# A change to a kernel

A Trainium2 kernel in raw Bass for eight cores. Each change is traced through the code before it is run; then its result is given, and at the end why.

## The inputs

From the reference program:

~~~python
D_MODEL = 1024
BATCH = 32
SEQ = 256
DEPTH = 2
DEC_BATCH = 8
DEC_SEQ = 4096
PAST_LEN = 256
GRID_W = 64
N_EVEN = (DEPTH + 1) // 2
N_ODD = DEPTH // 2
EPS = 1e-6
MLA_HEADS = 4
Q_LORA = 256
KV_LORA = 128
QK_NOPE = 128
QK_ROPE = 64
V_DIM = 128
MLA_WIDTH = MLA_HEADS * V_DIM
ROPE_THETA = 10000.0
Q_BLOCK = 128
POOL_WINDOWS = (2, 4, 8, 16)
POOL_GROUP = 128
POOL_WIDTH = len(POOL_WINDOWS) * POOL_GROUP
MIX_WIDTH_AB = MLA_WIDTH + POOL_WIDTH
SPLITS_AB = (Q_LORA, Q_LORA + KV_LORA, Q_LORA + KV_LORA + QK_ROPE,
             Q_LORA + KV_LORA + QK_ROPE + MLA_WIDTH,
             Q_LORA + KV_LORA + QK_ROPE + MLA_WIDTH + POOL_WIDTH)
IN_AB = Q_LORA + KV_LORA + QK_ROPE + MLA_WIDTH + 2 * POOL_WIDTH
CHUNK = 128
SGU_GROUPS = 4
C_WIDTH = D_MODEL
SGU_GROUP_DIM = C_WIDTH // SGU_GROUPS
IN_C = 3 * C_WIDTH
def setup_inputs(seed: int = 0) -> dict:
    key = jax.random.key(seed)
    ks = jax.random.split(key, 32)
    f32 = jnp.float32
    def nrm(k, shape, s=1.0):
        return jax.random.normal(k, shape, f32) * s
    def gain(k, shape):
        return 1.0 + 0.02 * jax.random.normal(k, shape, f32)
    D = D_MODEL
    return {
        "x_prompt": nrm(ks[0], (BATCH, SEQ, D)),
        "x_sample": nrm(ks[1], (DEC_BATCH, DEC_SEQ, D)),
        "cache_ckv": nrm(ks[2], (DEC_BATCH, N_EVEN, PAST_LEN, KV_LORA)),
        "cache_kpe": nrm(ks[3], (DEC_BATCH, N_EVEN, PAST_LEN, QK_ROPE)),
        "c": nrm(ks[4], (DEC_BATCH, D)),
        "c_ctx": nrm(ks[5], (D,)),
        "w_ada": nrm(ks[6], (DEPTH, D, 3 * D), 0.5 * D ** -0.5),
        "b_ada": nrm(ks[7], (DEPTH, 3 * D), 0.01),
        "norm_pre": gain(ks[8], (DEPTH, D)),
        "norm_post": gain(ks[9], (DEPTH, D)),
        "w_in_ap": nrm(ks[10], (N_EVEN, D, IN_AB), D ** -0.5),
        "q_norm": gain(ks[11], (N_EVEN, Q_LORA)),
        "w_uq": nrm(ks[12], (N_EVEN, Q_LORA, MLA_HEADS * (QK_NOPE + QK_ROPE)), Q_LORA ** -0.5),
        "kv_norm": gain(ks[13], (N_EVEN, KV_LORA)),
        "w_ukv": nrm(ks[14], (N_EVEN, KV_LORA, MLA_HEADS * (QK_NOPE + V_DIM)), KV_LORA ** -0.5),
        "w_pool": nrm(ks[15], (N_EVEN, len(POOL_WINDOWS), POOL_GROUP, POOL_GROUP), POOL_GROUP ** -0.5),
        "pool_scale": gain(ks[16], (N_EVEN, POOL_WIDTH)),
        "w_out_ap": nrm(ks[17], (N_EVEN, MIX_WIDTH_AB, D), MIX_WIDTH_AB ** -0.5),
        "w_in_c": nrm(ks[18], (N_ODD, D, IN_C), D ** -0.5),
        "sgu_ln_g": gain(ks[19], (N_ODD, C_WIDTH)),
        "sgu_ln_b": nrm(ks[20], (N_ODD, C_WIDTH), 0.01),
        "w_s": nrm(ks[21], (N_ODD, SGU_GROUPS, CHUNK, CHUNK), CHUNK ** -0.5),
        "b_s": gain(ks[22], (N_ODD, SGU_GROUPS, CHUNK)),
        "w_out_c": nrm(ks[23], (N_ODD, C_WIDTH, D), C_WIDTH ** -0.5),
    }
~~~

## The kernel

This version passes the check below. Parts that the changes do not touch are left out, as marked.

~~~python
import math
from contextlib import ExitStack
import numpy as np
import concourse.bass as bass
import concourse.mybir as mybir
from concourse.bass_utils import run_bass_kernel_spmd
F32 = mybir.dt.float32
BF16 = mybir.dt.bfloat16
AF = mybir.ActivationFunctionType
ALU = mybir.AluOpType
D = 1024
NCORES = 8
S_T = 4096
P_SEQ = 4
P_T = 256
PAST = 256
EPS = 1e-6
SM_SCALE = 192.0 ** -0.5
POOL_W = (2, 4, 8, 16)
QL0, KV0, KPE0, GA0, PI0, GB0 = 0, 256, 384, 448, 960, 1472
N_SB = S_T // 512
N_BLOCKS = N_SB + P_SEQ * P_T // 512
N_CACHED = (S_T + PAST) // 128
N_KEYS = N_CACHED + P_SEQ * P_T // 128
ARENA, ARENA_END = 16512, 229344
S_SLOTS = (1, 2)
def block(b):
    sample = b < N_SB
    return dict(b=b, sample=sample, j=0 if sample else 1, key0=4 * b if sample else N_CACHED + 4 * (b - N_SB))
def make_plan():
# ... lines 31 to 34 left out
    def stage(k, adds=None, slot=False, **kw):
        if slot:
            sl = ring[rot[0] % len(ring)]
            rot[0] += 1
            kw.update(sl=sl, sn=n["s%d" % sl])
            adds = dict(adds or {}, **{"s%d" % sl: 1})
        plan.append(dict(n, k=k, **kw))
        for name, by in (adds or {}).items():
            n[name] += by
        return plan[-1]
    def spots(k, last):
        return [(s["sl"], s["sn"] + 1) for s in plan if s["k"] == k][-last:]
    def norm1(b):
        stage("norm1", {"rs": 1, "sq": 4, "xn": 4}, **block(b))
    def norm2(b):
        stage("norm2", {"rs": 1, "sq": 4}, **block(b))
        sq_end[b] = n["sq"]
        if b + 1 < N_BLOCKS:
            stage("load1", sq_end=sq_end[b], **block(b + 1))
    def rows1(b):
        stage("scale1", t_sl=spots("trans1", 2) if b == 2 else (), **block(b))
        if b + 1 < N_BLOCKS:
            stage("loadT", **block(b + 1))
    sq_end = {}
    units = []
    for b in range(N_SB):
        for hp in range(2):
            units.append(dict(block(b), hp=hp, seq=0, steps=N_CACHED))
            if b < 2:
                units.append(dict(block(N_SB + b), hp=0, seq=hp, steps=2))
    flat = [(i, u, jk) for i, u in enumerate(units) for jk in range(u["steps"])]
    def scores(f):
        if f < len(flat):
            i, u, jk = flat[f]
            sl = s_slots[f % 2]
            stage("s", {"s%d" % sl: 1}, f=f, i=i, jk=jk, sl=sl, sn=n["s%d" % sl], first=jk == 0 and u["hp"] == 0 and u["seq"] == 0,
                  hp=u["hp"] if u["sample"] else jk, **{k: u[k] for k in ("b", "sample", "seq", "key0")})
    def trans1(b):
        for p in range(2):
            stage("trans1", {"t": 1}, slot=True, p=p, **block(b))
    def gates1(B):
        for p in range(2):
            stage("gate", {"g": 1}, slot=True, p=p, p_sl=(), **B)
    def pooled(b, u_sl, sb_sl):
        for p in range(2):
            stage("pool", {"p": 1}, slot=True, p=p, u_sl=u_sl[2 * b:2 * b + (3 if b + 1 < N_SB else 2)], g_sl=sb_sl[2 * b:2 * b + 2], **block(b))
    stage("setup")
    rot[0] = 0
    for j in range(2):
        stage("scb", slot=True, c=j)
    norm1(0)
    stage("ada0", slot=True)
    trans1(0)
    stage("ada0b")
    stage("ada0fin", slot=True)
    for sl, v in spots("trans1", 2):
        stage("evac1", sl=sl, sn=v - 1, p=int((sl, v) == spots("trans1", 1)[0]), **block(0))
    u_sl, sb_sl = [], []
    for b in range(N_BLOCKS):
        B = block(b)
        stage("prefetch1", **B)
        if b == 0:
            stage("load1", **block(2))
        t_sl = spots("trans1", 2) if b < 2 else ()
        for p in range(2):
            stage("k", {"rs": 1, "sq": 4, "kd": 1}, slot=True, p=p, t_sl=t_sl, **B)
        if b == 0:
            gates1(B)
            stage("foldq", slot=True)
            for p in range(4):
                stage("foldu", slot=True, p=p)
        for p in range(2):
            stage("u", {"u": 1}, slot=True, p=p, fold_sl=spots("foldu", 4), **B)
        u_sl = spots("u", 2 * N_BLOCKS)
        if b == 0:
            norm1(1)
            stage("loadT", **block(2))
        elif 2 <= b < N_BLOCKS - 1:
            rows1(b + 1)
        if b:
            gates1(B)
        stage("qt", {"qt": 1}, slot=True, **B)
        if b == 1:
            stage("cache", slot=True)
# ... lines 119 to 121 left out
        if b + 2 < N_BLOCKS:
            norm2(b + 2)
        p_sl = spots("pool", 2)
        for p in range(2, 4):
            stage("gate", {"g": 1}, slot=True, p=p, p_sl=spots("pool", 2), **B)
            sb_sl.append(spots("gate", 1)[0])
            if p == 3 and 1 <= b < N_BLOCKS - 1:
                stage("h1", g_sl=spots("gate", 1), **block(b + 1))
        if b == 0:
            trans1(1)
        elif b + 1 == N_BLOCKS:
            s_slots = (rot[0] % 4, (rot[0] + 1) % 4)
# ... lines 134 to 140 left out
        for p in range(3):
            stage("q", {"q": 1}, slot=True, p=p, qt_sl=spots("qt", 1), fold_sl=spots("foldq", 1), **B)
        stage("store1", {"st": 1}, sa_sl=spots("gate", 4)[:2], q_sl=spots("q", 3), p_sl=p_sl, sq_end=sq_end[N_BLOCKS - 1] if b == N_BLOCKS - 2 else 0, **B)
    stage("end1", p_sl=spots("pool", 2), q_sl=spots("q", 3))
    later, early = {}, {}
    def tail(f, queue=later):
        for k, i, u, h, fin in queue.pop(f, []):
            stage(k, {} if k == "on" else {"m": 1}, i=i, h=h, **u)
            if fin:
                stage("store2", {"tail": 1}, **u)
                if u["b"] + 2 < N_SB:
                    stage("load2", **block(u["b"] + 2))
    stage("load2", **block(1))
    n_ada = 0
    for f, (i, u, jk) in enumerate(flat):
# ... lines 156 to 164 left out
        if last:
            stage("o", {"o": 1}, i=i, **u)
            split = u["sample"] and u["b"] < 2
            gap = (3, 4, 5) if split else (5, 7, 9)
            if u["sample"]:
# ... lines 170 to 176 left out
        if f == 20:
            stage("b2", {"m": 1})
        if u["sample"] and jk in (10, 15, 20, 25) and f > 40 and n_ada < 32:
            stage("ada1", {"adad": 2}, i=n_ada)
            n_ada += 1
# ... lines 182 to 184 left out
    def out1(b, t, o_end=0, m_end=0):
        stage("a", {"rs": 1, "sq": 1, "a": 1}, slot=True, t=t, o_end=o_end, m_end=m_end, **block(b))
        return plan[-1]
    def out2(s):
        stage("a2", {"rs": 1, "sq": 1, "a2": 1, "z": 1}, psl=s["sl"], psn=s["sn"], prs=s["rs"], t=s["t"], **block(s["b"]))
        return plan[-1]
    def out3(s):
        stage("a3", {"a3": 1}, prs=s["rs"], t=s["t"], **block(s["b"]))
    def fin1(b, t):
        stage("d", {"rs": 1, "sq": 1, "d": 1}, slot=True, t=t, **block(b))
        return plan[-1]
    def fin2(s, add=True):
        stage("d2", {"d2": 1, "z": 1}, psl=s["sl"], psn=s["sn"], prs=s["rs"], t=s["t"], **block(s["b"]))
        s["z2"] = plan[-1]["z"]
        if add:
            fin3(s)
    def fin3(s):
        stage("d3", {"d3": 1}, z2=s["z2"], t=s["t"], **block(s["b"]))
    def trans3(b):
        for p in range(2):
            stage("trans3", {"h": 1}, slot=True, p=p, **block(b))
    def trans3t(t):
        stage("trans3t", slot=True, t=t, **block(0))
        return [(plan[-1]["sl"], plan[-1]["sn"] + 1)]
    def vals(b, t, t_sl=None):
        stage("v", {"rs": 1, "v": 1}, slot=True, t=t, t_sl=t_sl or spots("trans3", 2), **block(b))
        return plan[-1]
    def vnorm(s):
        stage("vn", {"vn": 1}, prs=s["rs"], t=s["t"], pv=s["v"], **block(s["b"]))
    def ug(b, c):
        stage("ug", {"ug": 1}, slot=True, c=c, **block(b))
    def sv(b, c):
        stage("sv", {"sv": 1}, slot=True, c=c, **block(b))
# ... lines 218 to 307 left out
def build_program():
    nc = bass.Bass("TRN2", target_bir_lowering=False)
    def din(name, shape):
        return nc.dram_tensor(name, list(shape), F32, kind="ExternalInput").ap()
    def dout(name, shape):
        return nc.dram_tensor(name, list(shape), F32, kind="ExternalOutput").ap()
# ... lines 314 to 355 left out
    q_d = nc.dram_tensor("q_d", [N_BLOCKS, 128, 6, 512], BF16, kind="Internal").ap()
    sa_d = nc.dram_tensor("sa_d", [N_BLOCKS, 128, 4, 512], F32, kind="Internal").ap()
    mix_d = nc.dram_tensor("mix_d", [N_BLOCKS, 128, 8, 512], BF16, kind="Internal").ap()
    gp_d = nc.dram_tensor("gp_d", [2, 2, D], F32, kind="Internal").ap()
    rs_d = nc.dram_tensor("rs_d", [N_BLOCKS, 512], F32, kind="Internal").ap()
    sc_d = nc.dram_tensor("sc_d", [2, D], F32, kind="Internal").ap()
    with ExitStack() as es:
        where = [ARENA]
        def at(name, shape, dt):
            size = int(np.prod(shape[1:])) * (4 if dt == F32 else 2)
            t = nc.alloc_sbuf_tensor_at("sb_" + name, list(shape), dt, offset=where[0])
            where[0] += -(-size // 32) * 32
            return t
# ... lines 369 to 383 left out
        Gc = [at("Gc%d" % l, [128, 8, 2], F32) for l in range(2)]
        Sc = [mod0[:, 0], mod1[:, 1]]
# ... lines 386 to 404 left out
        hT = at("hT", [128, 8, 512], BF16)
        W_k = at("W_k", [128, 8, 448], BF16)
# ... lines 407 to 471 left out
        PT = at("PT", [128, 4, D], BF16)
# ... lines 473 to 491 left out
        W_outc = at("W_outc", [128, 8, 1024], BF16)
        assert end1 <= ARENA_END and where[0] <= ARENA_END
        where[0] = early3
        x3a = at("x3a", [128, 4, D], F32)
# ... lines 496 to 511 left out
        m2 = at("m2", [128, 2, 512], F32)
        assert where[0] <= phase1 + 59456
        x3 = [x3a, x3b]
        mix3 = [mix3a, mix3b]
        gateP = [gateP0, gateP1]
        x1n = vn
        z = [z3[:], m2[:].rearrange("p i c -> p (i c)")]
        SL = [es.enter_context(nc.psum_tensor("ps_%d" % i, [128, 1024], F32)) for i in range(4)]
        SLb = [s[:].bitcast(BF16) for s in SL]
        O0, O1 = SL[(S_SLOTS[1] + 1) % 4], SL[(S_SLOTS[1] + 2) % 4]
        O_bank = [O0[:, 0:512], O0[:, 512:1024], O1[:, 0:512]]
        misc = O1[:, 512:1024]
        misc_b = SLb[(S_SLOTS[1] + 2) % 4][:, 1024:2048]
        def sem(name):
            return es.enter_context(nc.semaphore("s_" + name))
        full = [sem("full%d" % i) for i in range(4)]
        free = [sem("free%d" % i) for i in range(4)]
        full_o, free_o, full_m, free_m = sem("full_o"), sem("free_o"), sem("full_m"), sem("free_m")
        cond_in, small_in, pef_in, ident_in, foldq_in, foldu_in = sem("cond_in"), sem("small_in"), sem("pef_in"), sem("ident_in"), sem("foldq_in"), sem("foldu_in")
        wk_in, wga_in, wg_in, cache_in, wuv_in, ws_in = sem("wk_in"), sem("wga_in"), sem("wg_in"), sem("cache_in"), sem("wuv_in"), sem("ws_in")
        bands_in, w_out_in, w_inc_in, w_outc_in = sem("bands_in"), sem("w_out_in"), sem("w_inc_in"), sem("w_outc_in")
        adap_in, adad_in = [sem("adap_in%d" % i) for i in range(4)], [sem("adad_in%d" % i) for i in range(5)]
        ones_ok = sem("ones_ok")
        adap_done, mods_ok, ident2_in = sem("adap_done"), sem("mods_ok"), sem("ident2_in")
        sct_ok, mod0_ok = sem("sct_ok"), sem("mod0_ok")
        x_in = [sem("x_in%d" % i) for i in range(2)]
        xT_in, x1_in = sem("xT_in"), sem("x1_in")
        rs_out, rs_in, xr_ok, hT_ok, hTa_ok = sem("rs_out"), sem("rs_in"), sem("xr_ok"), sem("hT_ok"), sem("hTa_ok")
        ropeT_in, ropeK_in = sem("ropeT_in"), sem("ropeK_in")
        sq_ok, rstd_ok, eps_ok, dve_step = sem("sq_ok"), sem("rstd_ok"), sem("eps_ok"), sem("dve_step")
        xn_ok, kd_ok, q_ok, w_ok = sem("xn_ok"), sem("kd_ok"), sem("q_ok"), sem("w_ok")
        kv_out = sem("kv_out")
        mixp_out = sem("mixp_out")
        qpp_out, qpp_in = sem("qpp_out"), sem("qpp_in")
        sa_out, q_out, mixb_out, mixa_out = ([sem("%s%d" % (s, i)) for i in range(2)] for s in ("sa_out", "q_out", "mixb_out", "mixa_out"))
        q2_in = [sem("q2_in%d" % i) for i in range(2)]
        oln_ok, olT_ok = sem("oln_ok"), sem("olT_ok")
        adas_in = [sem("adas_in%d" % i) for i in range(4)]
        scb_in, sc_out, adad_ok, gp_ok, gp_out = sem("scb_in"), sem("sc_out"), sem("adad_ok"), sem("gp_ok"), sem("gp_out")
        x3_in = [sem("x3_in%d" % i) for i in range(2)]
        mix_in = [sem("mix_in%d" % i) for i in range(2)]
        gp_in = [sem("gp_in%d" % i) for i in range(2)]
        y_out = [sem("y_out%d" % i) for i in range(2)]
        x1_ok, x1n_ok, vg_ok, bn_ok, vn_ok, th_ok, m1_ok, g_ok, y_ok = (
            sem("x1_ok"), sem("x1n_ok"), sem("vg_ok"), sem("bn_ok"), sem("vn_ok"), sem("th_ok"), sem("m1_ok"), sem("g_ok"), sem("y_ok"))
        plan, total = make_plan()
        w_out_v = w_out_ap.rearrange("(k p) n -> p k n", p=128)
        w_inc_v = w_in_c.rearrange("(k p) n -> p k n", p=128)
        w_outc_v = w_out_c.rearrange("(k p) n -> p k n", p=128)
        def rows(b, t0, nt, src, dst=False):
            r0 = b * 512 + t0 * 128 if b < N_SB else (b - N_SB) * 512 + t0 * 128
            ap = (xs if b < N_SB else xp) if src == "x" else (ys if b < N_SB else yp)
            return ap[r0:r0 + nt * 128, :].rearrange("(t p) c -> p t c", p=128)
        def rows4(b):
            r0 = b * 512 if b < N_SB else (b - N_SB) * 512
            return (xs if b < N_SB else xp)[r0:r0 + 512, :].rearrange("(p t) c -> p t c", t=4)
        def cols(b):
            r0 = b * 512 if b < N_SB else (b - N_SB) * 512
            return (xsT if b < N_SB else xpT)[:, r0:r0 + 512].rearrange("(k p) t -> p k t", p=128)
        def key_tile(a, t):
            return (a["key0"] + t) * 128
        def O_acc(n_, width=129):
            return O_bank[n_ // 3][:, (n_ % 3) * 130:(n_ % 3) * 130 + width]
# ... lines 575 to 726 left out
        def tensor_program():
            e = nc.tensor
            def over_k(out, lhs, rhs, last):
                for kk in range(8):
                    ins = e.matmul(out, lhs(kk), rhs(kk), start=kk == 0, stop=kk == 7)
                if last is not None:
                    ins.then_inc(last)
            def modulate(i0, i1):
                for i in range(i0, i1):
                    e.wait_ge(adap_in[i // 2], 16)
                    for c in range(2):
                        ins = e.matmul(SL[2][0:2, c * 512:(c + 1) * 512], scT[:, i, :], ada_p[i // 2][:, i % 2, c * 512:(c + 1) * 512], start=i == 0, stop=i == 7)
                    ins.then_inc(adap_done if i < 7 else full[2])
            def last_product(a, k0, k1):
                for i in range(2):
                    for kk in range(k0, k1):
                        ins = e.matmul(SL[a["sl"]][:, i * 512:(i + 1) * 512], gT[:, kk, a["t"] * 128:(a["t"] + 1) * 128],
                                       W_outc[:, kk, i * 512:(i + 1) * 512], start=kk == 0, stop=kk == 7)
                return ins
            for a in plan:
                k = a["k"]
                if "sl" in a and k not in ("pv", "evac1"):
                    S, Sb, done = SL[a["sl"]], SLb[a["sl"]], full[a["sl"]]
                    if a["sn"]:
                        e.wait_ge(free[a["sl"]], a["sn"])
# ... lines 752 to 772 left out
                            ins = e.matmul(S[:, m * 512 + h * 128: m * 512 + (h + 1) * 128], W_uqT[:, h, m * 128:(m + 1) * 128],
                                           W_ukT[:, h, :], start=True, stop=True)
                    ins.then_inc(done)
                elif k == "foldu":
                    if a["p"] == 0:
                        e.wait_ge(foldu_in, 32)
                    for i in range(2):
                        c0 = (2 * a["p"] + i) * 128
                        for g in range(4):
                            ins = e.matmul(S[:, i * 512 + g * 128: i * 512 + (g + 1) * 128], W_piT[:, g, c0:c0 + 128], W_pool[:, g, :],
                                           start=True, stop=True)
                    ins.then_inc(done)
                elif k == "trans1":
                    if a["b"] == 0:
                        e.wait_ge(ident_in, 16)
                    e.wait_ge(xn_ok, 4 * (a["b"] + 1))
                    for c in range(4):
                        for t in range(4):
                            ins = e.transpose(Sb[:, (c * 4 + t) * 128:(c * 4 + t + 1) * 128],
                                              xn[:, t, (4 * a["p"] + c) * 128:(4 * a["p"] + c + 1) * 128], ident[:])
                    ins.then_inc(done)
                elif k == "k":
                    if a["b"] == 0:
                        e.wait_ge(wk_in, 16)
                    if a["b"] == 0 and a["p"] == 0:
                        for i in range(14):
                            e.matmul(S[:, 0:448], W_k[:, 0, 0:128], W_k[:, 1, :], start=True, stop=True)
                    for sl, v in a["t_sl"]:
                        e.wait_ge(free[sl], v)
                    for i in range(2):
                        t = 2 * a["p"] + i
                        for kk in range(8):
                            if a["b"] >= 2 and t == 0 and kk < 6:
                                e.wait_ge(hT_ok, 6 * (a["b"] - 2) + kk + 1)
                            elif a["b"] >= 2 and t == 0:
                                e.wait_ge(hTa_ok, 2 * (a["b"] - 2) + kk - 5)
                            ins = e.matmul(S[:, i * 512:i * 512 + 448], hT[:, kk, t * 128:(t + 1) * 128], W_k[:, kk, :], start=kk == 0, stop=kk == 7)
                    ins.then_inc(done)
                elif k == "u":
                    if a["u"] == 0:
                        for sl, v in a["fold_sl"]:
                            e.wait_ge(free[sl], v)
                    for i in range(2):
                        t = 2 * a["p"] + i
                        over_k(S[:, i * 512:(i + 1) * 512], lambda kk: hT[:, kk, t * 128:(t + 1) * 128], lambda kk: W_u[:, kk, :],
                               done if i else None)
                elif k == "gate":
                    if a["g"] == 0:
                        e.wait_ge(wga_in, 16)
                    if a["g"] == 2:
                        e.wait_ge(wg_in, 16)
                    for i in range(2):
                        c0 = (2 * a["p"] + i) * 128
                        over_k(S[:, i * 512:(i + 1) * 512], lambda kk: W_g[:, c0 // 512, kk, c0 % 512:c0 % 512 + 128], lambda kk: hT[:, kk, :], done if i else None)
                elif k == "qt":
                    e.wait_ge(kd_ok, 2 * (a["b"] + 1))
                    for t in range(4):
                        for n_, src in enumerate((qn[:, t, 0:128], qn[:, t, 128:256], ckv_aug[:, a["key0"] + t, 0:128],
                                                  kpe_bf[:, t].rearrange("p d c -> p (d c)"))):
                            ins = e.transpose(Sb[:, (t * 4 + n_) * 128:(t * 4 + n_ + 1) * 128], src, ident[:])
                    ins.then_inc(done)
                elif k == "cache":
                    e.wait_ge(cache_in, 48)
                    for c in range(2):
                        e.transpose(Sb[:, c * 128:(c + 1) * 128], ckv_aug[:, N_CACHED - 2 + c, 0:128], ident[:])
                        ins = e.transpose(Sb[:, (2 + c) * 128:(3 + c) * 128], sb_cache[:, c].rearrange("p d c -> p (d c)"), ident[:])
                    ins.then_inc(done)
                elif k == "pool":
# ... lines 841 to 845 left out
                    for i in range(2):
                        g = 2 * a["p"] + i
                        parts = []
                        for t in range(-1, 5):
                            first = t == 0 and b == 0 if a["sample"] else t % 2 == 0
                            last = t == 3 and b == N_SB - 1 if a["sample"] else t % 2 == 1
                            if not a["sample"] and t in (-1, 4) or b == 0 and t == -1 or b == N_SB - 1 and t == 4:
                                continue
                            if t == -1:
# ... lines 855 to 887 left out
                elif k == "s":
                    if a["first"] and a["sample"]:
                        e.wait_ge(q2_in[a["b"] % 2], 32 * (a["b"] // 2 + 1))
                    if a["f"] and not a["sample"]:
                        e.wait_ge(qpp_in, 16)
                    q_ = q2[:, a["b"] % 2] if a["sample"] else qb[:, a["b"] % 2]
# ... lines 894 to 908 left out
                elif k == "pv":
# ... lines 910 to 912 left out
                    P_ = PT[:, a["f"] % 4]
# ... lines 914 to 964 left out
                elif k == "trans3":
                    e.wait_ge(x1n_ok, 4 * (a["b"] + 1))
                    for c in range(4):
                        for t in range(4):
                            ins = e.transpose(Sb[:, (c * 4 + t) * 128:(c * 4 + t + 1) * 128],
                                              x1n[:, t, (4 * a["p"] + c) * 128:(4 * a["p"] + c + 1) * 128], ident[:])
                    ins.then_inc(done)
                elif k == "v":
                    if a["v"] == 0:
                        e.wait_ge(w_inc_in, 128)
                    for sl, v in a["t_sl"]:
                        e.wait_ge(free[sl], v)
                    for i in range(2):
                        over_k(S[:, i * 512:(i + 1) * 512], lambda kk: h1T[:, kk, a["t"] * 128:(a["t"] + 1) * 128],
                               lambda kk: W_inc[:, kk, D + i * 512:D + (i + 1) * 512], done if i else None)
                elif k == "ug":
                    for i in range(2):
                        c0 = i * 2 * D + a["c"] * 128
                        over_k(S[:, i * 512:(i + 1) * 512], lambda kk: W_inc[:, kk, c0:c0 + 128], lambda kk: h1T[:, kk, :],
                               done if i else None)
                elif k == "sv":
# ... lines 986 to 992 left out
                elif k == "d":
                    if a["d"] == 0:
                        e.wait_ge(w_outc_in, 128)
                    if a["t"] == 0 and "split" not in a:
                        e.wait_ge(g_ok, 8 * (a["b"] + 1))
                    if "split" in a:
# ... lines 999 to 1007 left out
                    for i in range(2):
                        over_k(S[:, i * 512:(i + 1) * 512], lambda kk: gT[:, kk, a["t"] * 128:(a["t"] + 1) * 128],
                               lambda kk: W_outc[:, kk, i * 512:(i + 1) * 512], done if i else None)
        def scalar_program():
            e = nc.scalar
            def square(out, src, scale, sq, col):
                if sq >= 2:
                    e.wait_ge(sq_ok, sq - 1)
                e.activation(out=out, in_=src, func=AF.Square, scale=scale, accum_out=col).then_inc(sq_ok)
            for a in plan:
                k = a["k"]
                r = a["rs"] % 8
                if k == "setup":
                    for dst, src in ((badac0, b_ada0), (badac1, b_ada1), (nprec, npre_c), (npostc, npost_c), (qnc, qnorm_c), (lngc, ln_gc),
                                     (lnbc, ln_bc), (psc, pscale_c)):
                        e.dma_start(out=dst[:], in_=src[:]).then_inc(small_in, 16)
                    e.dma_start(out=kvn_bc[:], in_=kvn.partition_broadcast(128)).then_inc(small_in, 16)
                    e.dma_start(out=id2[:], in_=id2_d[:]).then_inc(ident2_in, 16)
                    e.wait_ge(cond_in, 48)
                    e.activation(out=scT[:], in_=condc[:], func=AF.Silu).then_inc(sct_ok)
                elif k == "scb":
                    e.wait_ge(full[a["sl"]], a["sn"] + 1)
                    e.activation(out=sc0[:, a["c"]], in_=SL[a["sl"]][:], func=AF.Silu).then_inc(free[a["sl"]])
                elif k == "norm1":
                    e.wait_ge(x_in[a["b"]], 64)
                    for t in range(4):
                        square(junk1[:, (a["sq"] + t) % 2], (x1, x1b)[a["b"]][:, t, :], 1.0 / 32.0, a["sq"] + t, ms[:, r, t:t + 1])
                elif k == "norm2":
                    e.wait_ge(x1_in, 16 * (a["b"] - 1))
                    for t in range(4):
                        square(junk1[:, (a["sq"] + t) % 2], x1[:, t, :], 1.0 / 32.0, a["sq"] + t, ms[:, r, t:t + 1])
                elif k == "h1":
                    for sl, v in a["g_sl"]:
                        e.wait_ge(full[sl], v)
                    e.wait_ge(xr_ok, 8 * (a["b"] - 1))
                    for c in range(6, 8):
                        e.activation(out=hT[:, c, :], in_=xr[:, c, :], func=AF.Identity, scale=Gc[0][:, c, a["j"]:a["j"] + 1],
                                     bias=Sc[0][:, c, a["j"]:a["j"] + 1]).then_inc(hTa_ok)
                elif k == "ada0fin":
                    e.wait_ge(full[2], 1)
                    e.activation(out=ada_r[0:2, :], in_=SL[2][0:2, :], func=AF.Identity).then_inc(free[2])
                elif k == ("trans1" if a.get("b") else "evac1") and a["p"] == 0:
                    if a["b"] == 0:
                        e.wait_ge(mod0_ok, 1)
                    e.wait_ge(full[a["sl"]], a["sn"] + 1)
                    for c in range(4):
                        ins = e.activation(out=hT[:, c, :], in_=SLb[a["sl"]][:, c * 512:(c + 1) * 512], func=AF.Identity,
                                           scale=Gc[0][:, c, a["j"]:a["j"] + 1], bias=Sc[0][:, c, a["j"]:a["j"] + 1])
                    ins.then_inc(free[a["sl"]])
                elif k == "k":
                    e.wait_ge(full[a["sl"]], a["sn"] + 1)
                    for i in range(2):
                        for n_, (c0, w) in enumerate(((0, 256), (256, 128))):
                            s_ = a["sq"] + 2 * i + n_
                            square(junk1[:, s_ % 2, 0:w], SL[a["sl"]][:, i * 512 + c0:i * 512 + c0 + w], w ** -0.5, s_,
                                   ms[:, r, 2 * i + n_:2 * i + n_ + 1])
                elif k == "foldu" and a["p"] % 2 == 0:
                    e.wait_ge(full[a["sl"]], a["sn"] + 1)
                    e.activation(out=W_u[:, 2 * a["p"]:2 * a["p"] + 2, :].rearrange("p k c -> p (k c)"), in_=SL[a["sl"]][:],
                                 func=AF.Identity).then_inc(free[a["sl"]])
                elif k == "u":
                    e.wait_ge(full[a["sl"]], a["sn"] + 1)
                    u0 = (4 * a["b"] + 2 * a["p"]) % 12
                    e.activation(out=u_ring[:, u0:u0 + 2, :].rearrange("p t c -> p (t c)"), in_=SL[a["sl"]][:], func=AF.Identity).then_inc(free[a["sl"]])
                elif k == "gate":
                    p = a["p"]
                    e.wait_ge(full[a["sl"]], a["sn"] + 1)
                    if p < 2 and a["b"] >= 2:
                        e.wait_ge(sa_out[a["b"] % 2], 16 * (a["b"] // 2))
                    if p >= 2:
                        for sl, v in a["p_sl"]:
                            e.wait_ge(free[sl], v)
                    dst = sa[:, a["b"] % 2, 2 * p:2 * p + 2] if p < 2 else sb[:, 2 * p - 4:2 * p - 2]
                    e.activation(out=dst.rearrange("p t c -> p (t c)"), in_=SL[a["sl"]][:], func=AF.Silu).then_inc(free[a["sl"]])
                elif k == "q" and a["p"] < 2:
                    e.wait_ge(full[a["sl"]], a["sn"] + 1)
                    if a["b"] >= 2:
# ... lines 1085 to 1096 left out
                elif k == "trans3t":
                    e.wait_ge(full[a["sl"]], a["sn"] + 1)
                    for c in range(8):
                        ins = e.activation(out=h1T[:, c, a["t"] * 128:(a["t"] + 1) * 128], in_=SLb[a["sl"]][:, c * 128:(c + 1) * 128],
                                           func=AF.Identity, scale=Gc[1][:, c, 0:1], bias=Sc[1][:, c, 0:1])
                    ins.then_inc(free[a["sl"]])
                elif k == "trans3" and a["p"] == 0:
                    e.wait_ge(full[a["sl"]], a["sn"] + 1)
                    for c in range(4):
                        ins = e.activation(out=h1T[:, c, :], in_=SLb[a["sl"]][:, c * 512:(c + 1) * 512], func=AF.Identity,
                                           scale=Gc[1][:, c, a["j"]:a["j"] + 1], bias=Sc[1][:, c, a["j"]:a["j"] + 1])
                    ins.then_inc(free[a["sl"]])
                elif k == "v":
# ... lines 1110 to 1126 left out
        def vector_program():
            e = nc.vector
            steps = [0]
            def step(ins):
                ins.then_inc(dve_step)
                steps[0] += 1
            def after_step():
                e.wait_ge(dve_step, steps[0])
            def modulation(i):
                for j in range(2):
                    e.wait_ge(free[j], 1)
                e.wait_ge(adad_in[i // 2 if i < 7 else 4], 16)
                for j in range(2):
                    if i:
                        e.wait_ge(mods_ok, 2 * i - 1 + j)
                    e.scalar_tensor_tensor(out=ada_j0[:, j], in0=ada_d[i // 2][:, i % 2], scalar=1.0, in1=sc0[:, j], op0=ALU.mult, op1=ALU.mult,
                                           accum_out=mod0[:, 0, i, j:j + 1]).then_inc(mods_ok)
            for a in plan:
                k = a["k"]
                if "sl" in a:
                    S, Sb, sl, sn = SL[a["sl"]], SLb[a["sl"]], a["sl"], a["sn"]
                if k == "setup":
                    e.memset(ckv_aug[:, :, 128:130], 1.0)
# ... lines 1150 to 1154 left out
                elif k == "ada0fin":
# ... lines 1156 to 1160 left out
                    for j in range(2):
                        e.tensor_tensor(out=mod0[:, 1, :, j], in0=S[:, 0:16].rearrange("p (c j) -> p c j", j=2)[:, :, j], in1=badac0[:, 1], op=ALU.add)
                        ins = e.tensor_tensor(out=mod0[:, 0, :, j], in0=mod0[:, 0, :, j], in1=badac0[:, 0], op=ALU.add)
                    ins.then_inc(free[sl])
                    e.wait_ge(free[sl], sn + 1)
                    for j in range(2):
                        ins = e.scalar_tensor_tensor(out=Gc[0][:, :, j], in0=mod0[:, 1, :, j], scalar=1.0, in1=nprec[:, 0, :],
                                                     op0=ALU.add, op1=ALU.mult)
                    ins.then_inc(mod0_ok)
                    e.wait_ge(mod0_ok, 1)
                elif k == "foldq":
# ... lines 1172 to 1181 left out
                    e.wait_ge(free[sl], sn + 1)
                elif k == "foldu" and a["p"] % 2 == 1:
                    e.wait_ge(full[sl], sn + 1)
                    e.tensor_copy(out=W_u[:, 2 * a["p"]:2 * a["p"] + 2, :].rearrange("p k c -> p (k c)"), in_=S[:]).then_inc(free[sl])
                elif k == "scale1":
                    e.wait_ge(xT_in, 16 * (a["b"] - 1))
                    e.wait_ge(rs_in, 16 * (a["b"] - 1))
                    for sl2, v in a["t_sl"]:
                        e.wait_ge(full[sl2], v)
                    if a["b"] > 2:
                        e.wait_ge(hTa_ok, 2 * (a["b"] - 2))
                        e.wait_ge(hT_ok, 6 * (a["b"] - 2))
                    for c in (6, 7, 0, 1, 2, 3, 4, 5):
                        e.tensor_tensor(out=xr[:, c, :], in0=xT[:, c, :], in1=rstd_bc[:], op=ALU.mult).then_inc(xr_ok)
                elif k == "h1":
                    for sl2, v in a["g_sl"]:
                        e.wait_ge(full[sl2], v)
                    e.wait_ge(xr_ok, 8 * (a["b"] - 1))
                    for c in range(6):
                        e.tensor_scalar(out=hT[:, c, :], in0=xr[:, c, :], scalar1=Gc[0][:, c, a["j"]:a["j"] + 1],
                                        scalar2=Sc[0][:, c, a["j"]:a["j"] + 1], op0=ALU.mult, op1=ALU.add).then_inc(hT_ok)
                elif k == "norm1":
                    r = a["rs"]
                    e.wait_ge(rstd_ok, r + 1)
                    for t in range(4):
                        e.tensor_scalar(out=xn[:, t, :], in0=(x1, x1b)[a["b"]][:, t, :], scalar1=rstd[:, r % 8, t:t + 1], scalar2=None,
                                        op0=ALU.mult).then_inc(xn_ok)
                elif k == ("trans1" if a.get("b") else "evac1") and a["p"] == 1:
                    e.wait_ge(full[sl], sn + 1)
                    for c in range(4):
                        ins = e.tensor_scalar(out=hT[:, 4 + c, :], in0=Sb[:, c * 512:(c + 1) * 512], scalar1=Gc[0][:, 4 + c, a["j"]:a["j"] + 1],
                                              scalar2=Sc[0][:, 4 + c, a["j"]:a["j"] + 1], op0=ALU.mult, op1=ALU.add)
                    ins.then_inc(free[sl])
                elif k == "k":
                    p, r = a["p"], a["rs"]
                    sample = a["sample"]
                    if p == 0 and a["b"] == N_SB + 1:
                        e.wait_ge(kv_out, 32)
                    e.wait_ge(rstd_ok, r + 1)
                    for i in range(2):
                        t = 2 * p + i
                        e.tensor_scalar(out=qn[:, t, :], in0=S[:, i * 512:i * 512 + 256], scalar1=rstd[:, r % 8, 2 * i:2 * i + 1], scalar2=None,
                                        op0=ALU.mult)
                        dst = ckv_aug[:, a["key0"] + t, 0:128] if sample else ckv_f[:, t, :]
                        ins = e.scalar_tensor_tensor(out=dst, in0=S[:, i * 512 + 256:i * 512 + 384], scalar=rstd[:, r % 8, 2 * i + 1:2 * i + 2],
                                                     in1=kvn_bc[:], op0=ALU.mult, op1=ALU.mult)
                    pe = S[:].rearrange("p (t c) -> p t c", t=2)[:, :, 384:448]
                    dup = kpe_bf[:, 2 * p:2 * p + 2]
                    if sample:
                        if p == 0:
                            e.wait_ge(ropeK_in, 16 * (a["b"] + 1))
                        C, R = ropeK[:, 2 * p:2 * p + 2, 0:64], ropeK[:, 2 * p:2 * p + 2, 64:128]
                        half = lambda ap, h: ap[:, :, h * 32:(h + 1) * 32]
                        e.tensor_tensor(out=half(kt2[:, p], 0), in0=half(pe, 1), in1=half(R, 0), op=ALU.mult)
                        e.tensor_tensor(out=half(kt2[:, p], 1), in0=half(pe, 0), in1=half(R, 1), op=ALU.mult)
                        e.tensor_tensor(out=kt1[:, p], in0=pe, in1=C, op=ALU.mult).then_inc(free[sl])
                        e.wait_ge(free[sl], sn + 1)
                        e.tensor_tensor(out=dup, in0=kt1[:, p].unsqueeze(2).to_broadcast([128, 2, 2, 64]),
                                        in1=kt2[:, p].unsqueeze(2).to_broadcast([128, 2, 2, 64]), op=ALU.add).then_inc(kd_ok)
                    else:
                        for d in range(2):
# ... lines 1243 to 1250 left out
                elif k == "qt":
                    e.wait_ge(full[sl], sn + 1)
                    src = Sb.rearrange("p (t n c) -> p t n c", t=4, n=4)
                    k0 = a["key0"] * 128
                    for m in range(2):
                        e.tensor_copy(out=qnT[:, m, :].rearrange("p (t c) -> p t c", t=4), in_=src[:, :, m, :])
                    e.tensor_copy(out=ckvT[:, k0:k0 + 512].rearrange("p (t c) -> p t c", t=4), in_=src[:, :, 2, :])
                    e.tensor_copy(out=kpeT[:, k0:k0 + 512].rearrange("p (t c) -> p t c", t=4), in_=src[:, :, 3, :]).then_inc(free[sl])
                elif k == "cache":
                    k0 = (N_CACHED - 2) * 128
                    e.wait_ge(full[sl], sn + 1)
                    e.tensor_copy(out=ckvT[:, k0:k0 + 256], in_=Sb[:, 0:256])
                    e.tensor_copy(out=kpeT[:, k0:k0 + 256], in_=Sb[:, 256:512]).then_inc(free[sl])
                elif k == "pool":
                    b, p = a["b"], a["p"]
# ... lines 1266 to 1274 left out
                    ins.then_inc(free[sl])
                elif k == "q" and a["p"] == 2:
                    b = a["b"]
                    dst = qb[:, b % 2, 4:6]
# ... lines 1279 to 1281 left out
                    if a["sample"]:
# ... lines 1283 to 1290 left out
                        e.tensor_tensor(out=dst[:, 0], in0=qt[:, 0, 0, :], in1=qt[:, 1, 1, :], op=ALU.subtract).then_inc(q_ok)
                        e.tensor_tensor(out=dst[:, 1], in0=qt[:, 0, 1, :], in1=qt[:, 1, 0, :], op=ALU.add).then_inc(q_ok)
                    else:
                        e.tensor_copy(out=dst.rearrange("p i c -> p (i c)"), in_=S[:]).then_inc(free[sl])
# ... lines 1295 to 1360 left out
                elif k == "a2":
# ... lines 1362 to 1374 left out
                    e.wait_ge(free[a["psl"]], a["psn"] + 1)
                    e.tensor_tensor(out=x3[b % 2][:, t, :], in0=z[a["z"] % 2 if a["sv"] else 0], in1=x3[b % 2][:, t, :], op=ALU.add).then_inc(x1_ok)
                elif k == "a3":
                    b, t = a["b"], a["t"]
# ... lines 1379 to 1447 left out
                elif k == "d3":
                    b, t = a["b"], a["t"]
                    e.tensor_tensor(out=x3[b % 2][:, t, :], in0=z[a["z2"] % 2], in1=x3[b % 2][:, t, :], op=ALU.add).then_inc(y_ok)
        def gpsimd_program():
            e = nc.gpsimd
            def root(src, r, w):
                e.tensor_scalar(out=epsd[:, r % 8, 0:w], in0=src, scalar1=EPS, scalar2=None, op0=ALU.add).then_inc(eps_ok)
                e.wait_ge(eps_ok, r + 2)
                e.tensor_tensor(out=rstd[:, r % 8, 0:w], in0=epsd[:, r % 8, 0:w], in1=mhalf[:, 0:w], op=ALU.pow).then_inc(rstd_ok)
            for a in plan:
                k = a["k"]
                if k == "setup":
# ... lines 1460 to 1462 left out
                    e.dma_start(out=W_ukT[:], in_=w_ukT[:]).then_inc(foldq_in, 16)
                    e.dma_start(out=W_k[:], in_=w_k[:]).then_inc(wk_in, 16)
                elif k == "ada0":
                    e.wait_ge(adap_done, 6)
# ... lines 1467 to 1491 left out
                elif k == "end1":
# ... lines 1493 to 1498 left out
                    for kk in range(8):
                        e.dma_start(out=W_out[:, kk, :], in_=w_out_v[:, kk, :]).then_inc(w_out_in, 16)
                    for kk in range(8):
                        e.dma_start(out=W_inc[:, kk, :], in_=w_inc_v[:, kk, :]).then_inc(w_inc_in, 16)
                    for kk in range(8):
                        e.dma_start(out=W_outc[:, kk, :], in_=w_outc_v[:, kk, :]).then_inc(w_outc_in, 16)
                elif k in ("a", "a2", "d"):
                    e.wait_ge(sq_ok, a["sq"] + 1)
# ... lines 1507 to 1516 left out
def _host_constants():
    ident = np.eye(128, dtype=np.float32)
    T = 512
    bands = np.zeros((128, 4, 416), np.float32)
    t = np.arange(T)
    for g, w in enumerate(POOL_W):
        lo = np.clip(t - w // 2, 0, T)
        hi = np.clip(t + w - w // 2, 0, T)
        A = np.zeros((T, T), np.float64)
# ... lines 1526 to 1538 left out
    C = np.concatenate([np.cos(ar), np.cos(ac)], axis=1)
    S = np.concatenate([np.sin(ar), np.sin(ac)], axis=1)
# ... lines 1541 to 1543 left out
_NC_CACHE = {}
# ... lines 1545 to 1587 left out
    for core in range(ncores):
# ... lines 1589 to 1600 left out
def assemble(outs, ncores=NCORES, p_seq=P_SEQ):
    y_sample = np.stack([outs[i]["ys"] for i in range(ncores)], axis=0).astype(np.float32)
    y_prompt = np.concatenate([outs[i]["yp"].reshape(p_seq, P_T, D) for i in range(ncores)], axis=0).astype(np.float32)
    new_ckv = np.concatenate([outs[i]["nckv"].reshape(p_seq, 1, P_T, 128) for i in range(ncores)], axis=0).astype(np.float32)
    new_kpe = np.concatenate([outs[i]["nkpe"].reshape(p_seq, 1, P_T, 64) for i in range(ncores)], axis=0).astype(np.float32)
    return (y_prompt, y_sample, new_ckv, new_kpe)
def kernel(**inputs):
    in_maps = make_in_maps(**inputs)
    if "nc" not in _NC_CACHE:
        _NC_CACHE["nc"] = build_program()
    res = run_bass_kernel_spmd(_NC_CACHE["nc"], in_maps, core_ids=list(range(NCORES)))
    return assemble(res.results)
~~~

## The check

Each version is built for the chip and then run in the instruction-level simulator with its race detector on. The run must end, and the outputs must be finite and agree with the reference within bounds. A version can fail by a data race, a semaphore race, a deadlock, NaN or inf, wrong values, a read of memory that it has not written, or a refusal by the build. The simulator fills memory that was never written with NaN and refuses most reads of bytes that still belong to an earlier tile. The race detector takes semaphore waits and drains, with what follows from them, as order. Queue order serves between TensorE's matmuls and transposes, except in the row-tile case below; on another engine it does not order a compute instruction's write after an earlier compute instruction's read, whatever the distance. It also counts as data races, when nothing orders them, two engines on one PSUM bank and 32-partition quadrant, reads included; two matmuls from different row tiles of one tiling mode into one bank and quadrant; and two Pool instructions in which different Q7 cores both read or both write the same 16 partitions, the cores being counted from each operand's start partition. A wait on an engine's compute instruction covers its earlier compute instructions. Most reads of SBUF or PSUM bytes last written under another tensor's name are refused, padding included.

## Change 1, to the kernel above

~~~diff
--- before.py
+++ after.py
@@ -87,8 +87,9 @@
     trans1(0)
     stage("ada0b")
     stage("ada0fin", slot=True)
-    for sl, v in spots("trans1", 2):
-        stage("evac1", sl=sl, sn=v - 1, p=int((sl, v) == spots("trans1", 1)[0]), **block(0))
+    (sl0, v0), (sl1, v1) = spots("trans1", 2)
+    stage("evac1", sl=sl0, sn=v0 - 1, p=0, **block(0))
+    stage("evac1", sl=sl1, sn=v1 - 1, sl0=sl0, sn0=v0 - 1, p=1, **block(0))
     u_sl, sb_sl = [], []
     for b in range(N_BLOCKS):
         B = block(b)
@@ -536,6 +537,7 @@
         sct_ok, mod0_ok = sem("sct_ok"), sem("mod0_ok")
         x_in = [sem("x_in%d" % i) for i in range(2)]
         xT_in, x1_in = sem("xT_in"), sem("x1_in")
+        h0a_ok, h0d_ok = sem("h0a_ok"), sem("h0d_ok")
         rs_out, rs_in, xr_ok, hT_ok, hTa_ok = sem("rs_out"), sem("rs_in"), sem("xr_ok"), sem("hT_ok"), sem("hTa_ok")
         ropeT_in, ropeK_in = sem("ropeT_in"), sem("ropeK_in")
         sq_ok, rstd_ok, eps_ok, dve_step = sem("sq_ok"), sem("rstd_ok"), sem("eps_ok"), sem("dve_step")
@@ -797,16 +799,21 @@
                     if a["b"] == 0 and a["p"] == 0:
                         for i in range(14):
                             e.matmul(S[:, 0:448], W_k[:, 0, 0:128], W_k[:, 1, :], start=True, stop=True)
-                    for sl, v in a["t_sl"]:
+                    for sl, v in a["t_sl"] if a["b"] else ():
                         e.wait_ge(free[sl], v)
                     for i in range(2):
                         t = 2 * a["p"] + i
-                        for kk in range(8):
+                        order = range(8) if a["b"] else (4, 5, 0, 6, 1, 7, 2, 3)
+                        for kk in order:
+                            if a["b"] == 0 and t == 0:
+                                (sl0, v0), (sl1, v1) = a["t_sl"]
+                                by_chunk = ((h0a_ok, 1), (h0a_ok, 2), (free[sl0], v0), (h0d_ok, 4), (h0d_ok, 1), (h0d_ok, 2), (h0d_ok, 3), (free[sl1], v1))
+                                e.wait_ge(*by_chunk[kk])
                             if a["b"] >= 2 and t == 0 and kk < 6:
                                 e.wait_ge(hT_ok, 6 * (a["b"] - 2) + kk + 1)
                             elif a["b"] >= 2 and t == 0:
                                 e.wait_ge(hTa_ok, 2 * (a["b"] - 2) + kk - 5)
-                            ins = e.matmul(S[:, i * 512:i * 512 + 448], hT[:, kk, t * 128:(t + 1) * 128], W_k[:, kk, :], start=kk == 0, stop=kk == 7)
+                            ins = e.matmul(S[:, i * 512:i * 512 + 448], hT[:, kk, t * 128:(t + 1) * 128], W_k[:, kk, :], start=kk == order[0], stop=kk == order[7])
                     ins.then_inc(done)
                 elif k == "u":
                     if a["u"] == 0:
@@ -1050,9 +1057,11 @@
                     if a["b"] == 0:
                         e.wait_ge(mod0_ok, 1)
                     e.wait_ge(full[a["sl"]], a["sn"] + 1)
-                    for c in range(4):
+                    for c in range(4 if a["b"] else 3):
                         ins = e.activation(out=hT[:, c, :], in_=SLb[a["sl"]][:, c * 512:(c + 1) * 512], func=AF.Identity,
                                            scale=Gc[0][:, c, a["j"]:a["j"] + 1], bias=Sc[0][:, c, a["j"]:a["j"] + 1])
+                        if a["b"] == 0 and c < 2:
+                            ins.then_inc(h0a_ok)
                     ins.then_inc(free[a["sl"]])
                 elif k == "k":
                     e.wait_ge(full[a["sl"]], a["sn"] + 1)
@@ -1206,7 +1215,14 @@
                     for t in range(4):
                         e.tensor_scalar(out=xn[:, t, :], in0=(x1, x1b)[a["b"]][:, t, :], scalar1=rstd[:, r % 8, t:t + 1], scalar2=None,
                                         op0=ALU.mult).then_inc(xn_ok)
-                elif k == ("trans1" if a.get("b") else "evac1") and a["p"] == 1:
+                elif k == "evac1" and a["p"] == 1:
+                    e.wait_ge(full[a["sl0"]], a["sn0"] + 1)
+                    e.wait_ge(full[sl], sn + 1)
+                    for c in (4, 5, 6, 7, 3):
+                        src = SLb[a["sl0"]][:, 1536:2048] if c == 3 else Sb[:, (c - 4) * 512:(c - 3) * 512]
+                        e.tensor_scalar(out=hT[:, c, :], in0=src, scalar1=Gc[0][:, c, 0:1], scalar2=Sc[0][:, c, 0:1],
+                                        op0=ALU.mult, op1=ALU.add).then_inc(h0d_ok if c != 7 else free[sl])
+                elif k == "trans1" and a["b"] and a["p"] == 1:
                     e.wait_ge(full[sl], sn + 1)
                     for c in range(4):
                         ins = e.tensor_scalar(out=hT[:, 4 + c, :], in0=Sb[:, c * 512:(c + 1) * 512], scalar1=Gc[0][:, 4 + c, a["j"]:a["j"] + 1],
~~~

### Trace

1. The hunks in order.
 - Plan: the two `evac1` stages are written out. The second gains `sl0`, `sn0`, the slot and count of the first transpose.
 - Semaphores: `h0a_ok` and `h0d_ok` are added.
 - TensorE `k`: for block 0 the two up-front `free` waits go. The contraction runs in the order 4,5,0,6,1,7,2,3 with one wait per chunk at t = 0, and `start`/`stop` follow that order.
 - ScalarE `evac1`, p = 0: chunks 0 to 2 instead of 0 to 3. Chunks 0 and 1 increment `h0a_ok`, chunk 2 increments `free`.
 - VectorE `evac1`, p = 1: chunks 4,5,6,7 from its own slot, then chunk 3 from the first slot. `h0d_ok` counts all but chunk 7, which increments `free`. The old branch is narrowed to `trans1` with nonzero b.

2. Slots. Lines 31 to 34 hold `ring` and are left out. `rot[0] = 0` comes before the two `scb` stages, and `ada0fin` on ScalarE reads `SL[2]` with `full[2]`, which fits a ring of 0,1,2,3. Then `scb` takes 0 and 1, `ada0` takes 2, `trans1` takes 3 and 0, `ada0fin` takes 1. `spots("trans1", 2)` gives (3, 1) and (0, 2): sl0 = 3, v0 = 1, sl1 = 0, v1 = 2. The second `evac1` has sl = 0, sn = 1, sl0 = 3, sn0 = 0. The first has sl = 3, sn = 0, p = 0. The keyword arguments go into `**kw`, and TensorE excludes `evac1` from its slot handling. Any other ring would still put the first transpose in one slot named alike to both engines.

3. Do the eight waits of `k` match the increments? VectorE runs (4, 5, 6, 7, 3): chunk 4 makes `h0d_ok` 1, chunk 5 makes 2, chunk 6 makes 3, chunk 7 increments `free[0]` to 2, and chunk 3 makes `h0d_ok` 4. `by_chunk` asks kk = 4 for (h0d_ok, 1), 5 for 2, 6 for 3, 7 for (free[0], 2), 3 for (h0d_ok, 4). ScalarE makes `h0a_ok` 1 and 2 for chunks 0 and 1, and `free[3]` 1 for chunk 2. All eight entries agree. Each new semaphore has a single incrementing engine, so no count can be met by another source. `free[0]` had its first increment from `scb` on ScalarE; the value 2 needs both that and chunk 7.

4. Is the accumulation group still sound? For block 0, `start=kk == order[0]` is kk = 4, the first issued, and `stop` is kk = 3, the last. For later blocks `order` is `range(8)`, whose indices 0 and 7 give the old flags. The PSUM page of the Trainium skill says the matmul that clears must be the first of its group, and it is. The fourteen warm-up matmuls write the first bank of the same slot before that start, on TensorE itself.

5. Could TensorE deadlock? At t = 0 it waits for engines that need only `full[3]`, `full[0]` and `mod0_ok`. Both transposes precede `k` in the plan, and `ada0fin` does too. ScalarE and VectorE do not wait on `k` before their `evac1`. There is no cycle here.

6. Slot reuse: `free[3]` now reaches 1 after ScalarE's chunk 2, while VectorE may still be reading chunk 3 from slot 3. Does the next user overwrite it? The stages after `ada0fin` in slot 1 are `k` p = 0 in slot 2 and `k` p = 1 in slot 3. TensorE reaches p = 1 only after p = 0, t = 0 has waited `h0d_ok` at 4, which the chunk 3 read itself raises. The overwrite is ordered.

7. Two engines now read slot 3. Which banks? A slot is `[128, 1024]` F32, 4 KiB per partition, two 2 KiB banks. In bf16 a bank is 1024 columns. Chunk c takes columns c*512 to (c+1)*512, so chunks 0 and 1 lie in the first bank and chunks 2 and 3 in the second.
 - ScalarE, chunk 2: `in_=SLb[a["sl"]][:, c * 512:(c + 1) * 512]` with c = 2 is 1024:1536, second bank.
 - VectorE, chunk 3: `src = SLb[a["sl0"]][:, 1536:2048]`, second bank.
 Both operands cover all 128 partitions, thus the same four quadrants. The columns are disjoint but the bank is one.

8. Is there any order between those two reads? VectorE's waits in the branch are `e.wait_ge(full[a["sl0"]], a["sn0"] + 1)`, that is `full[3]` ≥ 1, and `full[sl]` ≥ 2. Both are incremented by TensorE when the transposes end. Neither says anything about ScalarE's chunk 2. A wait on `free[3]` ≥ 1 would say it, and no such wait stands between chunk 7 and chunk 3. Earlier on its queue VectorE waited `mod0_ok`, which it raises itself and which ScalarE waits for before chunk 0; that orders ScalarE after VectorE's earlier work only.
 In the other direction, ScalarE does not wait on `h0d_ok` or on anything after `mod0_ok` and `full[3]`. VectorE's chunk 3 therefore has no path to or from ScalarE's chunk 2.

9. Might the four preceding VectorE instructions serve as enough delay? Distance in time is not a wait. The PSUM page of the Trainium skill states that ScalarE-read with VectorE-read in one bank and quadrant raises `PSUM_COLLISION`, with disjoint columns included, and the check counts reads. So the pair in step 7 is an unordered PSUM bank conflict on every schedule, by semaphore order. In the version before, ScalarE read all four chunks of slot 3 and VectorE only slot 0, so there was no such pair.

10. Remaining places. Operands: VectorE `tensor_scalar` takes one PSUM input and two SBUF scalars and writes bf16 SBUF, as its other chunks do. The new write to `hT[:, 3]` comes after no earlier printed user. Its readers follow `h0d_ok` 4. Block 1's overwrite by ScalarE waits `full` of the later `trans1`, which TensorE issues after block 0's reads of `hT`. Later VectorE `trans1` stages have b = 1 and meet `elif k == "trans1" and a["b"] and a["p"] == 1`. The block 0 `trans1` stages match no VectorE branch, as before. Removed waits: t = 0 waits for every chunk, so t = 1 to 3 and the later `u` and `gate` stages on TensorE are covered. The values stay right.

11. Weighing. Chunk counts, accumulation flags and slot reuse all close. The one fault is the shared second bank of slot 3: ScalarE's chunk 2 against VectorE's chunk 3, with no semaphore between them. It occurs once, at block 0, early in the run, and does not depend on an unseen line unless a left-out VectorE or ScalarE line added an order; the branches concerned are printed whole. The forecast is a data race reported on that PSUM bank.

Verdict before the run: it fails with a data race (chance of passing: 4 in 100).

### Result

The version failed with a data race.

~~~text
PsumBankConflict: PSUM bank conflict (core 0): DVE READ(ps_3) and the earlier Activation READ(ps_3) both use PSUM bank 7, partitions 0-31, and nothing orders them: the earlier instruction is Activation instruction #21 and engine DVE is only synchronized with Activation instructions through #18.
Prior Instruction I-16185 : ACT Activation out=[dt.bfloat16@sb_hT_77_set+1024:[[4096, 128], [1, 512]]] in=[dt.bfloat16@ps_3_set+1024:[[2048, 128], [1, 512]], dt.float32@sb_mod0_56_set+4:[[32, 128], [1, 1]], dt.float32@sb_Gc0_58_set+4:[[16, 128], [1, 1]], 0] func=ActivationFunctionType.Identity  update:S[s_free3]++1
Current Instruction I-18778 : DVE TensorScalarPtr out=[dt.bfloat16@sb_hT_77_set+1536:[[4096, 128], [1, 512]]] in=[dt.bfloat16@ps_3_set+1536:[[2048, 128], [1, 512]], dt.float32@sb_Gc0_58_set+6:[[16, 128], [1, 1]], dt.float32@sb_mod0_56_set+6:[[32, 128], [1, 1]]] op0=AluOpType.mult reverse0=False op1=AluOpType.add reverse1=False apply_transpose=False is_tensor_scalar_addr=False is_scalar_tensor_tensor=False is_tensor_tensor_scan=False negate_second_output=False  update:S[s_h0d_ok]++1
~~~

## Trying a fix

Steps 7 and 8 found this fault. Activation instruction #21, updating `s_free3`, is the chunk 2 read; the DVE read at `ps_3` offset 1536 is chunk 3. Both use bank 7. A `free[3]` wait of 1 directly before chunk 3 supplies the order and leaves chunks 4 to 7 unheld.

~~~diff
--- before.py
+++ after.py
@@ -1220,4 +1220,6 @@
                     e.wait_ge(full[sl], sn + 1)
                     for c in (4, 5, 6, 7, 3):
+                        if c == 3:
+                            e.wait_ge(free[a["sl0"]], a["sn0"] + 1)
                         src = SLb[a["sl0"]][:, 1536:2048] if c == 3 else Sb[:, (c - 4) * 512:(c - 3) * 512]
                         e.tensor_scalar(out=hT[:, c, :], in0=src, scalar1=Gc[0][:, c, 0:1], scalar2=Sc[0][:, c, 0:1],
~~~

ScalarE raises `free[3]` to 1 on chunk 2, its last read of slot 3, so VectorE's read of chunk 3 follows it. ScalarE needs only `full[3]` and `mod0_ok`, which VectorE raises earlier, so no cycle arises. The next increment of `free[3]` comes from block 0's second `k` stage, later on VectorE. TensorE refills slot 3 only after `h0d_ok` reaches 4. The remaining risk is a second fault in unprinted lines that the first one hid. Chance of passing: 93 in 100.

The patched version passed the check.

The run confirms that one wait on `free[3]` before chunk 3 closes the race and shows no second fault in the simulator; the patched version was not run on a chip. The patch cures the fault; chunk 3 can no longer overlap ScalarE's chunks 0 to 2. "its last read of slot 3" holds for `evac1` alone: ScalarE reads slot 3 again in block 0's second `k` stage.

## Why change 1 failed

The rule that decides the case: accesses by two engines to one PSUM bank and quadrant must be ordered, reads included and disjoint columns too. The check and the PSUM page of the Trainium skill both state it. Before the change ScalarE read all four chunks of slot 3 and VectorE only slot 0.

On a chip an overlap raises `PSUM_COLLISION` and mostly returns wrong data; whether these two overlap in time is not run.

The trace in hindsight. The forecast was right, and by the real cause. Steps 7 and 8 decided it, and they hold. Step 2 rested on the left-out `ring`, and the message confirms `ps_3` and `s_free3`. Step 8 leaned on VectorE lines partly left out in `ada0fin`; the message's "only synchronized with Activation instructions through #18" settles that none of them supplied the order. The trace named no second fault, and the patched version showed none.

To carry over. When work on one PSUM slot is split between two engines, convert each chunk's columns to bytes and check that the split falls on a 2 KiB bank boundary, that the two engines keep to different 32-partition quadrants, or that a wait orders their accesses, reads included, in the shared bank.
